# Attention output matmuls of all three mixers: paired issue order, MLA steps grouped by two, deeper score buffers and a full-width max transpose

A Trainium2 kernel in Tile, reviewed for correctness before it was run.

## The reference

~~~python
import functools
import jax, jax.numpy as jnp
from jax import lax
import numpy as np
D_MODEL = 1024
BATCH = 1
SEQ = 1024
DEPTH = 2
CHUNK = 64
Q_BLOCK = 128
MLA_HEADS = 8
MLA_NOPE = 64
MLA_ROPE = 32
MLA_V = 64
Q_LORA = 384
KV_LORA = 256
ROPE_THETA = 10000.0
SB_HEADS = 8
SB_DIM = 64
C_HEADS = 16
C_DIM = 64
LEFT_CHUNKS = 8
BAND = (LEFT_CHUNKS + 1) * CHUNK
REL_CLIP = 256
D_FF = -(-8 * D_MODEL // (3 * 256)) * 256
EVEN_IN = Q_LORA + KV_LORA + MLA_ROPE + 3 * SB_HEADS * SB_DIM
MIX_EVEN = MLA_HEADS * MLA_V + SB_HEADS * SB_DIM
MIX_ODD = C_HEADS * C_DIM
N_EVEN = (DEPTH + 1) // 2
N_ODD = DEPTH // 2
RMS_EPS = 1e-6
kernel_name = "hybrid_mla_stickbreak_chunkband_encoder"
def rms_norm(x, g):
    x32 = x.astype(jnp.float32)
    y = x32 * lax.rsqrt(jnp.mean(x32 * x32, axis=-1, keepdims=True) + RMS_EPS)
    return (y * g.astype(jnp.float32)).astype(x.dtype)
def rope_tables(seq, dim):
    pos = jnp.arange(seq, dtype=jnp.float32)
    inv_freq = ROPE_THETA ** (-jnp.arange(0, dim, 2, dtype=jnp.float32) / dim)
    ang = pos[:, None] * inv_freq[None, :]
    return jnp.cos(ang), jnp.sin(ang)
def apply_rope(x, cos, sin):
    half = x.shape[-1] // 2
    c, s = cos.astype(x.dtype), sin.astype(x.dtype)
    x1, x2 = x[..., :half], x[..., half:]
    return jnp.concatenate([x1 * c - x2 * s, x2 * c + x1 * s], axis=-1)
def swiglu(u, w_gate, w_up, w_down):
    return (jax.nn.silu(u @ w_gate) * (u @ w_up)) @ w_down
def mla_stick_breaking_mixer(u, w_in, g_cq, w_uq, g_ckv, w_ukv, w_out):
    bsz, seq, _ = u.shape
    proj = u @ w_in
    o1 = Q_LORA
    o2 = o1 + KV_LORA
    o3 = o2 + MLA_ROPE
    nb = SB_HEADS * SB_DIM
    c_q, c_kv, k_r = proj[..., :o1], proj[..., o1:o2], proj[..., o2:o3]
    q_b = proj[..., o3:o3 + nb].reshape(bsz, seq, SB_HEADS, SB_DIM)
    k_b = proj[..., o3 + nb:o3 + 2 * nb].reshape(bsz, seq, SB_HEADS, SB_DIM)
    v_b = proj[..., o3 + 2 * nb:].reshape(bsz, seq, SB_HEADS, SB_DIM)
    cos, sin = rope_tables(seq, MLA_ROPE)
    q_a = (rms_norm(c_q, g_cq) @ w_uq).reshape(bsz, seq, MLA_HEADS, MLA_NOPE + MLA_ROPE)
    q_a = jnp.concatenate([q_a[..., :MLA_NOPE],
                           apply_rope(q_a[..., MLA_NOPE:], cos[:, None, :], sin[:, None, :])], axis=-1)
    kv = (rms_norm(c_kv, g_ckv) @ w_ukv).reshape(bsz, seq, MLA_HEADS, MLA_NOPE + MLA_V)
    k_rope = apply_rope(k_r, cos, sin)
    k_a = jnp.concatenate([kv[..., :MLA_NOPE],
                           jnp.broadcast_to(k_rope[:, :, None, :], (bsz, seq, MLA_HEADS, MLA_ROPE))], axis=-1)
    v_a = kv[..., MLA_NOPE:]
    scale_a = (MLA_NOPE + MLA_ROPE) ** -0.5
    scale_b = SB_DIM ** -0.5
    outs_a, outs_b = [], []
    for blk in range(seq // Q_BLOCK):
        t0 = blk * Q_BLOCK
        kend = t0 + Q_BLOCK
        t_pos = t0 + jnp.arange(Q_BLOCK)[:, None]
        s_pos = jnp.arange(kend)[None, :]
        s_a = jnp.einsum('bqhd,bkhd->bhqk', q_a[:, t0:kend], k_a[:, :kend]).astype(jnp.float32) * scale_a
        chunk_ok = (s_pos // CHUNK) <= (t_pos // CHUNK)
        p_a = jax.nn.softmax(jnp.where(chunk_ok, s_a, -jnp.inf), axis=-1)
        outs_a.append(jnp.einsum('bhqk,bkhd->bqhd', p_a.astype(v_a.dtype), v_a[:, :kend]))
        z = jnp.einsum('bqhd,bkhd->bhqk', q_b[:, t0:kend], k_b[:, :kend]).astype(jnp.float32) * scale_b
        before = s_pos < t_pos
        log_keep = jnp.where(before, jax.nn.log_sigmoid(-z), 0.0)
        log_between = lax.cumsum(log_keep, axis=3, reverse=True) - log_keep
        w_b = jnp.where(before, jnp.exp(jax.nn.log_sigmoid(z) + log_between), 0.0)
        outs_b.append(jnp.einsum('bhqk,bkhd->bqhd', w_b.astype(v_b.dtype), v_b[:, :kend]))
    o_a = jnp.concatenate(outs_a, axis=1).reshape(bsz, seq, MLA_HEADS * MLA_V)
    o_b = jnp.concatenate(outs_b, axis=1).reshape(bsz, seq, SB_HEADS * SB_DIM)
    return jnp.concatenate([o_a, o_b], axis=-1) @ w_out
def chunk_band_mixer(u, w_qkv, rel_bias, w_out):
    bsz, seq, _ = u.shape
    n_chunks = seq // CHUNK
    qkv = (u @ w_qkv).reshape(bsz, n_chunks, CHUNK, 3, C_HEADS, C_DIM)
    q, k, v = qkv[:, :, :, 0], qkv[:, :, :, 1], qkv[:, :, :, 2]
    pad = ((0, 0), (LEFT_CHUNKS, 0), (0, 0), (0, 0), (0, 0))
    k_p = jnp.pad(k, pad)
    v_p = jnp.pad(v, pad)
    scores = jnp.concatenate(
        [jnp.einsum('bnqhd,bnkhd->bnhqk', q, k_p[:, i:i + n_chunks]) for i in range(LEFT_CHUNKS + 1)],
        axis=-1).astype(jnp.float32) * (C_DIM ** -0.5)
    q_in = jnp.arange(CHUNK)[:, None]
    j = jnp.arange(BAND)[None, :]
    rel = (LEFT_CHUNKS - j // CHUNK) * CHUNK + q_in - j % CHUNK
    bias = rel_bias[:, jnp.clip(rel, -REL_CLIP, REL_CLIP) + REL_CLIP]
    valid = (jnp.arange(n_chunks)[:, None] - LEFT_CHUNKS + j // CHUNK) >= 0
    scores = scores + bias.astype(jnp.float32)[None, None]
    p = jax.nn.softmax(jnp.where(valid[None, :, None, None, :], scores, -jnp.inf), axis=-1).astype(v.dtype)
    parts = [jnp.einsum('bnhqk,bnkhd->bnqhd', p[..., i * CHUNK:(i + 1) * CHUNK], v_p[:, i:i + n_chunks])
             for i in range(LEFT_CHUNKS + 1)]
    o = functools.reduce(jnp.add, parts)
    return o.reshape(bsz, seq, MIX_ODD) @ w_out
def setup_inputs(seed: int = 0) -> dict:
    key = jax.random.key(seed)
    ks = jax.random.split(key, 17)
    f32 = jnp.float32
    def nrm(k, shape, fan_in):
        return jax.random.normal(k, shape, f32) * (fan_in ** -0.5)
    def gain(k, shape):
        return 1.0 + 0.05 * jax.random.normal(k, shape, f32)
    return {
        "x": jax.random.normal(ks[0], (BATCH, SEQ, D_MODEL), f32),
        "ev_w_in": nrm(ks[1], (N_EVEN, D_MODEL, EVEN_IN), D_MODEL),
        "ev_g_cq": gain(ks[2], (N_EVEN, Q_LORA)),
        "ev_w_uq": nrm(ks[3], (N_EVEN, Q_LORA, MLA_HEADS * (MLA_NOPE + MLA_ROPE)), Q_LORA),
        "ev_g_ckv": gain(ks[4], (N_EVEN, KV_LORA)),
        "ev_w_ukv": nrm(ks[5], (N_EVEN, KV_LORA, MLA_HEADS * (MLA_NOPE + MLA_V)), KV_LORA),
        "ev_w_out": nrm(ks[6], (N_EVEN, MIX_EVEN, D_MODEL), MIX_EVEN),
        "od_w_qkv": nrm(ks[7], (N_ODD, D_MODEL, 3 * MIX_ODD), D_MODEL),
        "od_rel_bias": 0.1 * jax.random.normal(ks[8], (N_ODD, C_HEADS, 2 * REL_CLIP + 1), f32),
        "od_w_out": nrm(ks[9], (N_ODD, MIX_ODD, D_MODEL), MIX_ODD),
        "g_mix": gain(ks[10], (DEPTH, D_MODEL)),
        "g_ffn": gain(ks[11], (DEPTH, D_MODEL)),
        "w_gate": nrm(ks[12], (DEPTH, D_MODEL, D_FF), D_MODEL),
        "w_up": nrm(ks[13], (DEPTH, D_MODEL, D_FF), D_MODEL),
        "w_down": nrm(ks[14], (DEPTH, D_FF, D_MODEL), D_FF),
        "g_final": gain(ks[15], (D_MODEL,)),
    }
def reference(x, ev_w_in, ev_g_cq, ev_w_uq, ev_g_ckv, ev_w_ukv, ev_w_out,
              od_w_qkv, od_rel_bias, od_w_out, g_mix, g_ffn, w_gate, w_up, w_down, g_final):
    h = x
    for layer in range(DEPTH):
        u = rms_norm(h, g_mix[layer])
        if layer % 2 == 0:
            i = layer // 2
            h = h + mla_stick_breaking_mixer(u, ev_w_in[i], ev_g_cq[i], ev_w_uq[i],
                                             ev_g_ckv[i], ev_w_ukv[i], ev_w_out[i])
        else:
            i = layer // 2
            h = h + chunk_band_mixer(u, od_w_qkv[i], od_rel_bias[i], od_w_out[i])
        u = rms_norm(h, g_ffn[layer])
        h = h + swiglu(u, w_gate[layer], w_up[layer], w_down[layer])
    return rms_norm(h, g_final)
_drawn_inputs = setup_inputs
def setup_inputs(seed=0):
    import zlib
    import numpy as np
    out = dict(_drawn_inputs(seed))
    spreads = {}
    factors = {'ev_g_cq': 8.0, 'ev_g_ckv': 8.0, 'od_rel_bias': 31.517, 'g_ffn': 5.368}
    for name, (base, spread) in spreads.items():
        noise = np.random.default_rng([zlib.crc32(name.encode()), seed]).standard_normal(out[name].shape)
        drawn = base * np.exp(spread * noise) if base else spread * noise
        out[name] = __import__('jax').numpy.asarray(drawn.astype(out[name].dtype))
    for name, factor in factors.items():
        out[name] = (out[name] * factor).astype(out[name].dtype)
    return out
~~~

## The kernel before

This version passed the check below.

Parts that the change does not touch are left out, as marked.

~~~python
from collections import defaultdict
from contextlib import ExitStack, contextmanager
import numpy as np
import concourse.bass as bass
import concourse.tile as tile
from concourse import mybir
from concourse._compat import with_exitstack
F32 = mybir.dt.float32
F32R = mybir.dt.float32r
AF = mybir.ActivationFunctionType
ALU = mybir.AluOpType
AX = mybir.AxisListType
P = 128
S = 1024
D = 1024
KD = D // P
HALF = 512
FT = 22
GROUPS = [3, 3, 3, 2]
NEG = -(2.0 ** 100)
ZMAX = 88.0
MM_US = 0.216
HEAP = 60
LOADS = 4
AHEAD = 2
LAG = 2
TOGETHER = 4
G_MIX0, G_FFN0, G_MIX1, G_FFN1, G_FIN, G_CQ, G_CKV, G_N = 0, 8, 16, 24, 32, 40, 43, 45
MIX0_TEMPS = {"a": (4, 1024), "b": (3, 1024), "c": (4, 1024), "f": (3, 512)}
BAND_TEMPS = {"a": (6, 1024), "b": (2, 1024), "f": (2, 512), "bias": (3, 1280), "t": (2, 512), "y": (4, 512)}
FFN_TEMPS = {"vr": (4, 512), "vh": (3, 512), "vl": (3, 512), "s": (4, 512), "e": (8, 512), "x": (3, 512)}
HI, LO = 4, 3
class Stream:
    def __init__(self):
        self.h = [[], []]
        self.u = [([], []), ([], [])]
        self.acc = [None, None]
        self.r = [None, None]
        self.rc = [None, None]
        self.ops = {x: [] for x in ("11", "21", "22", "t1", "t2", "t3", "t4")}
class Weight:
    def __init__(self, parts, per=HALF):
        self.parts, self.per = parts, per
    def at(self, c, n):
        hi, lo = self.parts[c // self.per]
        cs = slice(c % self.per, c % self.per + n)
        return hi[:, cs], lo[:, cs]
class Pinned:
    def __init__(self, tc, eng):
        self.tc, self.eng = tc, eng
    def __getattr__(self, name):
        f = getattr(self.eng, name)
        return lambda *a, **k: self.tc.keep_in_program_order(f(*a, **k))
class PinnedCore:
    def __init__(self, tc):
        nc = tc.nc
        self.sync = nc.sync
        self.tensor, self.vector, self.scalar, self.gpsimd = (
            Pinned(tc, e) for e in (nc.tensor, nc.vector, nc.scalar, nc.gpsimd))
class Pair:
    def __init__(self, trunk, t, n, srcs):
        self.k, self.t, self.n = trunk, t, n
        self.srcs, self.raw, self.parts, self.home = srcs, {}, {}, {}
    def tile(self, x, part):
        home = self.home.get(x)
        if home is None:
# ... lines 67 to 81 left out
    def hi(self, x):
        t = self.tile(x, "h")
        self.parts[x] = [t, None]
        self.k.nc.scalar.copy(t[:, :self.n], self.raw[x][:, :self.n])
    def lo(self, x):
        t = self.tile(x, "l")
# ... lines 88 to 90 left out
class Seven:
    ORDER = "1256374"
    USES = {"1": ("11", "11"), "2": ("12", "21"), "5": ("s1", "t1"), "6": ("s2", "t2"), "3": ("s4", "22"),
# ... lines 94 to 114 left out
class Trunk:
    def __init__(self, ctx, tc, a):
        self.tc, self.nc, self.a = tc, tc.nc, a
        self.n = 0
        pool = lambda name, bufs, **k: ctx.enter_context(tc.tile_pool(name=name, bufs=bufs, **k))
        self.cp = pool("consts", 1)
        self.wp = pool("weights", 1)
        self.hp = pool("heap", HEAP)
        self.lp = pool("loads", LOADS)
        self.sp = pool("small", 4)
        pool("gap", 1).tile([P, 32], F32, name="gap")
# ... lines 126 to 133 left out
    def phase(self, name, temps):
        with self.tc.tile_pool(name=name, bufs=1) as self.tp:
            self.temps = temps
            yield
    def unit(self, dt=F32, shape=(P, HALF)):
        return self.hp.tile(list(shape), dt, tag="u", name=self.nm("u"))
    def load(self, src):
        t = self.lp.tile([P, HALF], F32, tag="ld", name=self.nm("ld"))
        self.nc.sync.dma_start(t, src)
        return t
    def tmp(self, role, dt=F32, shape=None):
# ... lines 145 to 147 left out
        return self.tp.tile(list(shape), dt, tag=role, bufs=bufs, name=self.nm(role))
    def bank(self):
        return self.ps.tile([P, HALF], F32, tag="mm", bufs=2, name=self.nm("mm"))
    def banks(self):
        return self.ps.tile([P, 2, HALF], F32, tag="z", bufs=2, name=self.nm("z"))
    def out_bank(self):
        return self.ps.tile([P, HALF], F32, tag="o", bufs=2, name=self.nm("o"))
    def load_consts(self):
        nc, a, cp = self.nc, self.a, self.cp
        self.g = cp.tile([P, G_N], F32, name="gains")
        nc.sync.dma_start(self.g, a["gains"])
        small = cp.tile([P, 48], F32, name="scalars")
        self.eps = small[:, 0:1]
        nc.vector.memset(self.eps, 1e-6)
        self.ones = cp.tile([P, P], F32, name="ones")
        nc.vector.memset(self.ones, 1.0)
        self.ident = cp.tile([P, P], F32, name="ident")
        nc.gpsimd.affine_select(out=self.ident, in_=self.ones, pattern=[[1, P]], compare_op=ALU.is_equal,
                                fill=0.0, base=0, channel_multiplier=-1)
        raw = self.tmp("f")
        nc.gpsimd.affine_select(out=raw[:, 0:P], in_=self.ones, pattern=[[-1, P]], compare_op=ALU.is_ge,
                                fill=0.0, base=0, channel_multiplier=1)
        nc.vector.memset(raw[:, P:2 * P], 1.0)
        nc.vector.memset(raw[:, 2 * P:], 0.0)
        self.masks = cp.tile([P, HALF], F32R, name="masks")
        nc.vector.tensor_copy(self.masks, raw)
        self.tri, self.carry_ones = self.masks[:, 0:P], self.masks[:, P:2 * P]
        self.zeros = self.masks[:, 2 * P:3 * P]
        self.maxes = [cp.tile([P, 2, 32], F32, name=f"maxes{i}") for i in range(2)]
        for m in self.maxes:
            nc.vector.memset(m, 0.0)
        self.negblk = small[0:4, 16:20]
        nc.vector.memset(self.negblk, -1.0)
        nc.gpsimd.affine_select(out=self.negblk, in_=self.negblk, pattern=[[1, 4]],
                                compare_op=ALU.is_equal, fill=0.0, base=0, channel_multiplier=-1)
    @contextmanager
    def pinned(self):
        nc, self.nc = self.nc, PinnedCore(self.tc)
        yield
        self.nc = nc
    def eng(self, e):
        return self.nc.gpsimd if e[0] == "p" else self.nc.vector
    def round_to(self, eng, hi, src):
        if eng[0] == "a":
            self.nc.scalar.copy(hi, src)
        else:
            self.eng(eng).tensor_copy(hi, src)
    def rest(self, eng, lo, src, hi):
        self.eng(eng).tensor_tensor(lo, src, hi.bitcast(F32), ALU.subtract)
    def split(self, src, hi, lo, eng_hi="act", eng_lo="pool"):
        self.round_to(eng_hi, hi, src)
        self.rest(eng_lo, lo, src, hi)
    def wtile(self, t, part, dt):
        if t:
            return self.tmp("v" + part, dt)
        return self.wp.tile([P, HALF], dt, tag="w" + part, bufs=4, name=self.nm("w" + part))
# ... lines 204 to 210 left out
    def weight(self, src, n=1024, eng_hi="act", eng_lo="pool", into=None, raws=None):
# ... lines 212 to 218 left out
        return Weight(parts)
    def mm3(self, out, wh, wl, xh, xl, first, last, onto=False):
        mm = self.nc.tensor.matmul
        mm(out, wh, xh, start=first, stop=False, skip_group_check=onto)
        mm(out, wh, xl, start=False, stop=False, skip_group_check=onto)
        mm(out, wl, xh, start=False, stop=last, skip_group_check=onto)
    def dense(self, out, w, x, ks, m=P):
        for i, k in enumerate(ks):
# ... lines 227 to 243 left out
    def rstd(self, acc, dim, ps=None):
        nc = self.nc
        n = acc.shape[-1]
        ps = (self.out_bank() if ps is None else ps)[:, :n]
        nc.tensor.matmul(ps, self.ones, acc, start=True, stop=True)
        l, r = (self.unit()[:, :n] for _ in range(2))
        nc.scalar.activation(l, ps, AF.Ln, bias=self.eps, scale=1.0 / dim)
# ... lines 251 to 256 left out
    def feed(self, s, hf, t, gi, eng="dve"):
# ... lines 258 to 263 left out
        s.acc[hf] = self.square_sum(s.acc[hf], t, eng)
    def close(self, s, hf, dim=D, columns=False):
        ps = self.out_bank()
        s.r[hf] = self.rstd(s.acc[hf], dim, ps)
        if columns:
            self.columns(s, hf, ps)
    def columns(self, s, hf, ps):
        nc = self.nc
        for b in range(4):
            nc.tensor.matmul(ps[:, b:b + 1], s.r[hf][0:1, b * P:(b + 1) * P], self.ones[0:1, 0:1],
                             start=True, stop=True)
        s.rc[hf] = self.sp.tile([P, 4], F32, tag="rc", name=self.nm("rc"))
        nc.vector.tensor_copy(s.rc[hf], ps[:, 0:4])
    def halves(self, tiles):
        return [tuple(t[:, c:c + HALF] for t in tiles) for c in (0, HALF)]
    def start(self, vts, proj):
# ... lines 280 to 318 left out
        events += [(7.9, root, 0), (10.2, put, 0), (15.2, root, 1), (99, put, 1)]
        for _, f, *args in sorted(events, key=lambda e: e[0]):
            f(*args)
        return s
    def spill(self, name):
        return [[self.dp.tile([P, HALF], F32, name=f"{name}{h}_{k}") for k in range(KD)] for h in range(2)]
    def out_loads(self, o_row, last, parts):
        for k in range(KD):
            if k != last:
                t, hi, lo = self.load(o_row[k]), self.unit(F32R), self.unit(F32R)
                self.split(t, hi, lo, "act", "pool" if k % 2 else "dve")
# ... lines 330 to 401 left out
    def hidden(self, layer, i, s, spill, at, after):
# ... lines 403 to 409 left out
        def put(p, t, ps):
            if p in "156":
                c = kept[p, t] = self.lp.tile([P, HALF], F32, tag="ld", name=self.nm("ld")) if p == "1" else self.tmp("e")
# ... lines 413 to 466 left out
        return sv
    def down(self, layer, i0, c, rnd, ops, total):
        nc, a = self.nc, self.a
        c0, n = 2 * i0 * P, c * P
# ... lines 471 to 474 left out
        def put(p, t, ps):
            m = 2 * (2 * rnd + t)
            h = total(*{"1": (0, m), "2": (0, m), "5": (1, m + 1), "7": (1, m + 1), "6": (1, m), "3": (1, m),
                        "4": (0, m + 1)}[p])
            nc.vector.tensor_tensor(h, ps, h, ALU.add)
# ... lines 480 to 482 left out
    def ffn(self, layer, s, rest, goff, h_d, parts, hold, done):
# ... lines 484 to 487 left out
        for i in range(npair):
            names = ("11", "21", "12", "22") if i >= plain else raws + ("t1", "t2", "t3", "t4")
            spill.append({x: [self.dp.tile([P, HALF], F32, name=f"f{layer}_{i}_{x}{e}")
                              for e in range(1 if i < plain and x in raws else 2)] for x in names})
        hs = [[None] * KD, [None] * KD]
        at, after = defaultdict(list), defaultdict(list)
        def total(hf, m):
            if hs[hf][m] is None:
                hs[hf][m] = self.unit()
# ... lines 497 to 504 left out
        for _ in range(KD):
            next(rest)
        with self.pinned():
            todo = [self.hidden(layer, i, s, spill, at, after) for i in range(npair)]
            prev, i0 = todo[-1], 0
            groups = []
            for c in GROUPS[:-1]:
                ops = {x: [] for x in s.ops}
                groups.append((prev, i0, c, ops))
                todo += [self.down(layer, i0, c, rnd, ops, total) for rnd in range(2)]
                prev, i0 = todo[-1], i0 + c
            steps = [(sv, p, t) for sv in todo for p in Seven.ORDER for t in range(2)]
# ... lines 517 to 522 left out
            for g, (before, j0, c, ops) in enumerate(groups):
                for p in Seven.ORDER:
                    x, n, n1 = Seven.USES[p][1], before.when[p, 1], before.when["1", 1]
                    for k in range(c):
# ... lines 527 to 532 left out
                        else:
                            after[n + 1].append(lambda i=i, x=x, ops=ops: ops[x].append(operand(i, x)))
            first = groups[0][0].when
            need = [x for m in (0, 4) for x in ((0, m), (0, m + 2), (1, m + 1), (1, m + 3), (1, m), (1, m + 2),
                                                (0, m + 1), (0, m + 3))]
            for n, who in enumerate(need):
                k = first["1", 0] - 4 if n < 4 else first[Seven.ORDER[n // 2 - 2], 1] + 2
                after[k].append(lambda who=who: total(*who))
            c = GROUPS[-1]
            last = {}
            for x, p in (("11", "1"), ("21", "2"), ("12", "5"), ("22", "6")):
                after[todo[-1].when[p, 1] + 2].append(
                    lambda x=x: last.update({x: [operand(i, x) for i in range(i0, i0 + c)]}))
            todo1 = self.blocks1(s, goff)
            after[0].append(lambda: next(todo1))
# ... lines 548 to 582 left out
        c0 = 2 * i0 * P
        h1 = [[[p[e] for x in "12" for p in last[f"{x}{hf + 1}"]] for e in range(2)] for hf in range(2)]
        wsrc = lambda m: a["w_down"][layer, m, :, c0:c0 + 2 * c * P]
        def add(w, hf, m, cs=slice(0, HALF)):
# ... lines 587 to 641 left out
    def flush(self):
        while self.pending:
# ... lines 644 to 648 left out
            self.pending = keep
    def weave(self, attn, total, fill, cost):
        done = spent = 0.0
        for w in attn:
            done += w
            while spent < cost * done / total:
                got = next(fill, None)
                if got is None:
                    break
                spent += got
        for _ in fill:
            pass
    def values(self, wsrc, s, kper, nk, ng, vts, hfs):
        nc = self.nc
        u = s.u
        ws = [self.weight(x, eng_lo="dve") for x in wsrc]
        ncol = ng * 256
        per = HALF // ncol
        for b0 in range(4 * hfs[0], 4 * hfs[-1] + 4, per):
            ps = self.bank()
            for k in range(nk):
                for b in range(per):
                    hf, r = divmod(b0 + b, 4)
                    ts = slice(r * P, (r + 1) * P)
                    wh, wl = ws[k // kper].at(k % kper * ncol, ncol)
                    self.mm3(ps[:, b * ncol:(b + 1) * ncol], u[hf][0][k][:, ts], u[hf][1][k][:, ts],
                             wh, wl, k == 0 and b == 0, k == nk - 1 and b == per - 1)
                    yield 3 * MM_US * ncol / HALF
            self.put_values(s, ps, b0, ncol, vts)
    def put_values(self, s, ps, b0, ncol, vts):
        for g in range(ncol // P):
            if b0 % 4 == 0:
                vts[g].append(self.unit(F32, (P, 4, P)))
            for b in range(b0, b0 + HALF // ncol):
                hf, r = divmod(b, 4)
                v, q = vts[g][hf][:, r, :], ps[:, (b - b0) * ncol + g * P:][:, :P]
                self.nc.scalar.activation(v, q, AF.Identity, scale=s.rc[hf][:, r:r + 1])
    def weighted(self, o, vt, j, w, cs, first, last):
        for e in range(2):
            rh = slice(64 * e, 64 * e + 64)
            self.nc.tensor.matmul(o[rh, cs], vt[j // 4][:, j % 4, rh], w[:, e, cs], start=first, stop=last)
    def sb_project(self, p, s, out):
        for i in range(2):
            w = self.weight(self.a["w_qkb"][2 * p + i], eng_hi="dve", eng_lo="dve")
            for hf in range(2):
                ps = self.bank()
                yield from self.dense(ps, w, s.u[hf], range(KD))
                self.sb_put(i, ps, s.r[hf], out)
    def sb_put(self, i, ps, r, out):
        nc = self.nc
        qq, kk, kl = out
        t = self.unit()
        nc.vector.scalar_tensor_tensor(t, ps, 1.0 if i else 0.125, r, ALU.mult, ALU.mult)
        x, y, l = (self.unit(F32R) for _ in range(3))
        move = lambda dst, rd, src, rs: nc.sync.dma_start(dst[rd, :].bitcast(F32), src[rs, :].bitcast(F32))
        up, down = slice(0, 64), slice(64, 128)
        if i:
            l = [l, self.unit(F32R)]
            self.round_to("act", x, t)
            for e, (rows, rest) in enumerate(((up, down), (down, up))):
                self.rest("dve", l[e][rows, :], t[rows, :], x[rows, :])
                nc.gpsimd.memset(l[e][rest, :].bitcast(F32), 0.0)
        else:
            self.split(t, x, l, "act", "dve")
        move(y, down, x, down)
        move(y, up, x if i else l, down)
        move(x, down, x if i else l, up)
        for e in range(2):
            (qq, kk)[i][e].append((x, y)[e])
        if i:
            kl.append(l)
    def sb_attend(self, p, proj, vt, o_d):
        for hf in range(2):
            st = {}
            for j in range(4 * hf + 3, -1, -1):
                self.sb_step(p, hf, j, proj, vt, st, o_d)
                yield 1.0 if j < 4 * hf else 1.0 - 0.244 * (j - 4 * hf)
    def sb_step(self, p, hf, j, proj, vt, st, o_d):
        nc = self.nc
        mm = nc.tensor.matmul
        qq, kk, kl = proj
        kh, r = divmod(j, 4)
# ... lines 731 to 736 left out
        def causal(t):
            nc.gpsimd.affine_select(out=t, in_=t, pattern=[[0, 2], [1, P]], compare_op=ALU.is_gt,
                                    fill=0.0, base=0, channel_multiplier=-1)
        def scores():
            z = self.banks()
            for e in range(2):
                mm(z[:, e, cs], kk[e][kh][:, ks], qq[e][hf][:, cs], start=True, stop=False)
                mm(z[:, e, cs], kl[kh][e][:, ks], qq[e][hf][:, cs], start=False, stop=True)
            zc, t = self.tmp("a"), self.tmp("b")
            nc.vector.tensor_scalar(zc[:, :, cs], z[:, :, cs], ZMAX, None, ALU.min)
# ... lines 747 to 756 left out
        def weights():
# ... lines 758 to 762 left out
            for e in range(2):
                mm(b[:, e, cs], self.tri, x["sh"][:, e, cs], start=True, stop=False)
            if not top:
                for e in range(2):
                    mm(b[:, e, cs], self.carry_ones, carry[:, e, cs], start=False, stop=False)
            for e in range(2):
                mm(b[:, e, cs], self.tri, x["sl"][:, e, cs], start=False, stop=True)
            if j > 0:
                nc.scalar.copy(carry[0:1, :, cs], b[0:1, :, cs])
# ... lines 772 to 778 left out
        def outputs():
            if top:
                st["o"] = self.out_bank()
                mm(st["o"], self.zeros, self.masks, start=True, stop=False)
            self.weighted(st["o"], vt, j, x["zc"], cs, False, j == 0)
            if j == 0:
                ot = self.tmp("f")
                nc.scalar.copy(ot, st["o"])
                nc.sync.dma_start(o_d[hf][4 + p], ot)
        idle = [lambda: None] * (LAG - 1)
        self.step(scores, *idle, weights, *idle, outputs)
    def mla_latent(self, tiles, s, raw):
        nc, a = self.nc, self.a
# ... lines 792 to 830 left out
    def mla_keys(self, p, s, out, role, hfs):
        nc, a = self.nc, self.a
        w = self.weight(a["w_uk"][p], 256)
        for hf in hfs:
            ps = self.bank()
            yield from self.dense(ps, w, s.u[hf], range(2))
            for e in range(2):
                rh = slice(64 * e, 64 * e + 64)
                hi, lo = self.unit(F32R), self.unit(F32R)
                t = self.tmp(role, F32, (P, HALF))
                nc.vector.tensor_tensor(t[0:64, :], ps[rh, :], s.r[hf][rh, :], ALU.mult)
                self.split(t[0:64, :], hi[0:64, :], lo[0:64, :])
                nc.sync.dma_start(hi[64:128, :].bitcast(F32), self.kc[hf][64:128, :])
                nc.sync.dma_start(lo[64:96, :].bitcast(F32), self.kc[hf][0:32, :])
                out[e].append((hi, lo))
    def mla_query(self, h, s, out, role, hfs):
        nc, a = self.nc, self.a
        w = self.weight(a["w_uq"][h], 384)
        for hf in hfs:
            ps = self.bank()
            yield from self.dense(ps, w, s.u[hf], range(3))
            t = self.tmp(role, F32, (P, HALF))
            self.rope(t, ps, self.cs[hf], 0)
            hi, lo = self.unit(F32R), self.unit(F32R)
            self.split(t[0:96, :], hi[0:96, :], lo[0:96, :])
            nc.sync.dma_start(hi[96:128, :].bitcast(F32), self.kc[hf][32:64, :])
            out.append((hi, lo))
    def mla_project(self, p, cq, ckv, out, role="c", hfs=(0, 1)):
        yield from self.mla_keys(p, ckv, out[1], role, hfs)
        for e in range(2):
            yield from self.mla_query(2 * p + e, cq, out[0][e], role, hfs)
    def neg_max_rows(self, m2, nh, dsts):
        nc = self.nc
        self.maxes.append(self.maxes.pop(0))
        m = self.maxes[0]
        nc.vector.reduce_max(m[:, :, 0:4], m2[:, :, :, :nh], axis=AX.X)
        mt = self.banks()
        nc.tensor.matmul(mt[0:36, 0, 0:P], m.rearrange("p a b -> p (a b)")[:, 0:36], self.ident, start=True, stop=True)
        for e in range(2):
            nc.vector.tensor_tensor(dsts[e].rearrange("p (a b) -> p a b", a=4),
                                    mt[32 * e:32 * e + 4, 0, None, 0:P].to_broadcast([4, 4, P]),
                                    self.negblk[:, :, None].to_broadcast([4, 4, P]), ALU.mult)
    def mla_max(self, hf, proj):
        nc = self.nc
        qs, ks = proj
        m2 = self.sp.tile([P, 2, 4, 2], F32, tag="m2", name=self.nm("m2"))
        for r in range(4):
            for kh in range(hf + 1):
                n = HALF if kh < hf else (r + 1) * P
                kr = 96 if kh < hf else 104
                z = self.banks()
                for e in range(2):
                    nc.tensor.matmul(z[:, e, :n], qs[e][hf][0][0:kr, r * P:(r + 1) * P],
                                     ks[e][kh][0][0:kr, :n], start=True, stop=True)
                nc.vector.reduce_max(m2[:, :, r, kh], z[:, :, :n], axis=AX.X)
            yield
        self.neg_max_rows(m2, hf + 1, [qs[e][hf][0][96:100, :] for e in range(2)])
        yield
    def soft_step(self, lag, scores, cs, st, vt, j, first, last, dest):
        x = {}
        def front():
            ex = x["ex"] = self.tmp("a")
            scores(ex)
            if first:
                st["ex"] = ex
            else:
                old = st["ex"]
                if "esum" not in st:
                    st["esum"] = self.tmp("b")
                    if cs.start:
                        self.nc.scalar.copy(st["esum"][:, :, 0:cs.start], old[:, :, 0:cs.start])
                else:
                    old = st["esum"]
                self.eng("dve" if dest[2] else "pool").tensor_tensor(st["esum"][:, :, cs], old[:, :, cs], ex[:, :, cs],
                                                                     ALU.add)
        def back():
            if first:
                st["o"] = self.out_bank()
            self.weighted(st["o"], vt, j, x["ex"], cs, first, last)
            if last:
                self.soft_finish(st["o"], st["esum"], *dest)
        self.step(front, *[lambda: None] * (lag - 1), back)
    def soft_finish(self, o, esum, row, k, keep):
        nc = self.nc
        den = self.banks()[:, 0, :]
        for e in range(2):
            nc.tensor.matmul(den[64 * e:64 * e + 64, :], self.ones[:, 0:64], esum[:, e, :], start=True, stop=True)
        r, ot = self.tmp("f"), self.tmp("f")
        nc.scalar.activation(r, den, AF.Ln)
        nc.scalar.activation(r, r, AF.Exp, scale=-1.0)
        nc.vector.scalar_tensor_tensor(den, den, -1.0, r, ALU.mult, ALU.mult)
        nc.vector.scalar_tensor_tensor(r, den, 2.0, r, ALU.add, ALU.mult)
        nc.vector.tensor_tensor(ot, o, r, ALU.mult)
        if keep:
            hi, lo = self.unit(F32R), self.unit(F32R)
            self.split(ot, hi, lo, "dve", "dve")
            row[k] = (hi, lo)
        else:
            nc.sync.dma_start(row[k], ot)
    def mla_attend(self, p, hf, proj, vt, o_d):
        nc = self.nc
        mm = nc.tensor.matmul
        qs, ks = proj
        st = {}
        nj = 4 * hf + 4
        for j in range(nj):
            kh, r = divmod(j, 4)
            bs = slice(r * P, (r + 1) * P)
            diag = kh == hf
            cs = slice(r * P if diag else 0, HALF)
            kr = 104 if diag else 100
            def scores(ex, kh=kh, bs=bs, cs=cs, kr=kr):
                z = self.banks()
                for e in range(2):
                    qh, ql = qs[e][hf]
                    kth, ktl = ks[e][kh]
                    mm(z[:, e, cs], kth[0:kr, bs], qh[0:kr, cs], start=True, stop=False)
                    mm(z[:, e, cs], kth[0:96, bs], ql[0:96, cs], start=False, stop=False)
                    mm(z[:, e, cs], ktl[0:96, bs], qh[0:96, cs], start=False, stop=True)
                nc.scalar.activation(ex[:, :, cs], z[:, :, cs], AF.Exp, scale=96 ** -0.5)
            self.soft_step(2 * LAG, scores, cs, st, vt, j, j == 0, j == nj - 1, (o_d[hf], p, p == 3))
            yield 1.0 if not diag else 1.0 - 0.25 * r
    def band_project(self, p, s, out, hfs=(0, 1)):
        nc, a = self.nc, self.a
        for i in range(2):
            w = self.weight(a["w_qk1"][2 * p + i], eng_hi="dve", eng_lo="dve" if p == 0 else "pool")
            for hf in hfs:
                ps = self.bank()
                yield from self.dense(ps, w, s.u[hf], range(KD))
                t = self.tmp("t")
                nc.vector.scalar_tensor_tensor(t, ps, 1.0 if i else 0.125, s.r[hf], ALU.mult, ALU.mult)
                for e in range(2):
                    x, y = self.unit(F32R), self.tmp("y", F32R) if i and e == 0 else self.unit(F32R)
                    rh = slice(64 * e, 64 * e + 64)
                    rl = slice(64 - 64 * e, 128 - 64 * e)
                    self.split(t[rh, :], x[rh, :], (x[rl, :], y[0:64, :])[i == 0], "act", "dve")
                    if i == 0:
                        nc.sync.dma_start(x[rl, :].bitcast(F32), x[rh, :].bitcast(F32))
                    else:
                        nc.scalar.copy(y[0:64, :], t[rh, :])
                        nc.gpsimd.memset(y[64:68, :].bitcast(F32), 1.0)
                    out[i][e].append((x, y))
    def band_bias(self, p, name):
        nc, a = self.nc, self.a
        t = self.tmp("bias", F32, (P, 2, 640))
        for e in range(2):
            nc.sync.dma_start(t[:, e, :], a[name][2 * p + e])
        nc.gpsimd.memset(t[64:128, :, 0:64], NEG)
        nc.gpsimd.memset(t[0:64, :, 576:640], NEG)
        return t
    def band_max(self, hf, proj, tq):
        nc = self.nc
        qs, ks = proj
        m2 = self.sp.tile([P, 2, 4, 2], F32, tag="m2", name=self.nm("m2"))
        for r in range(4):
            i = 4 * hf + r
            for kh in range(hf + 1):
# ... lines 988 to 993 left out
                for e in range(2):
                    nc.tensor.matmul(z[:, e, :n], qs[e][hf][0][:, r * P:(r + 1) * P], ks[e][kh][0][:, k0:k0 + n],
                                     start=True, stop=True)
                for e in range(2):
                    nc.vector.tensor_tensor_reduce(out=z[:, e, :n], in0=z[:, e, :n], in1=tq[:, e, y0:y0 + n],
# ... lines 999 to 1002 left out
        yield
    def band_attend(self, p, hf, proj, tk, vt, o_d):
        nc = self.nc
        mm = nc.tensor.matmul
        qs, ks = proj
        st = {}
        order = [0, 1, 2, 3] if hf == 0 else [3, 4, 5, 6, 7, 2, 1, 0]
        for n, j in enumerate(order):
# ... lines 1011 to 1014 left out
            xs = slice((i0 - j) * P, (i1 - j + 1) * P)
            def scores(ex, kh=kh, bs=bs, cs=cs, xs=xs):
                z = self.banks()
                for e in range(2):
                    mm(z[:, e, cs], ks[e][kh][0][:, bs], qs[e][hf][0][:, cs], start=True, stop=False)
                    mm(z[:, e, cs], ks[e][kh][1][0:68, bs], qs[e][hf][1][0:68, cs], start=False, stop=True)
                nc.vector.tensor_tensor(ex[:, :, cs], z[:, :, cs], tk[:, :, xs], ALU.add)
                nc.scalar.activation(ex[:, :, cs], ex[:, :, cs], AF.Exp)
            self.soft_step(LAG + 1 + TOGETHER - 1 - n % TOGETHER, scores, cs, st, vt, j, n == 0, n == len(order) - 1, (o_d[hf], p, p == 7))
            yield 1.0 - 0.25 * (3 - i1 + i0)
    def with_max(self, steps, maxes, skip, every=1):
        for n, w in enumerate(steps):
            if n >= skip and (n - skip) % every == 0:
                next(maxes, None)
            yield w
        for _ in maxes:
            pass
    def chain(self, *gens):
# ... lines 1033 to 1040 left out
    def mixer0(self, h_d):
        nc, a = self.nc, self.a
        o_d = self.spill("o0_")
        out = Stream()
        ks = [4, 5, 6, 7, 0, 1, 2, 3]
        half = lambda hf, *e: self.out_half(hf, a["w_out0"], o_p[hf], lambda hf, m: a["x"][hf, m], ks, out, h_d, *e)
        with self.phase("mix0", MIX0_TEMPS):
            self.load_consts()
            vts = [[] for _ in range(4)]
# ... lines 1050 to 1066 left out
            for p in range(4):
# ... lines 1068 to 1073 left out
                else:
                    fill, cost = prepare(), 73.0
                self.weave(self.ending(self.sb_attend(p, proj, vts[p], o_d)) if p == 3 else
                           self.sb_attend(p, proj, vts[p], o_d), 9.24, fill, cost)
                proj = nxt
            for p in range(4):
                nxt = ([[], []], [[], []])
                first, second = (self.mla_attend(p, hf, mla, va[p], o_d) for hf in range(2))
                top = lambda hf: self.mla_max(hf, mla)
                if p < 3:
                    att = self.chain(self.with_max(first, top(1), 0), self.with_max(second, self.mla_max(0, nxt), 4))
                    fill, cost = self.mla_project(p + 1, cq, ckv, nxt), 13.0
                    if p == 2:
                        fill, cost = self.mla_project(3, cq, ckv, nxt, "c", [0]), 8.0
                    self.weave(att, 7.0, fill, cost)
                else:
                    o_p = [[None] * KD, [None] * KD]
                    first = self.with_max(first, self.out_loads(o_d[0], 3, o_p[0]), 0)
                    second = self.with_max(second, self.out_loads(o_d[1], 3, o_p[1]), 0)
                    fill = self.chain(self.mla_project(3, cq, ckv, mla, "c", [1]), self.free(top(1)))
                    self.weave(self.ending(first), 2.5, fill, 4.0)
                    o_p[0][3] = o_d[0][3]
                    self.weave(self.ending(second), 6.5, half(0), 41.5)
                    o_p[1][3] = o_d[1][3]
                mla = nxt
        return out, half(1, 1)
    def mixer1(self, u, h_d, h2_d):
        a = self.a
        o_d = self.spill("o1_")
        out = Stream()
        half = lambda hf, *e: self.out_half(hf, a["w_out1"], o_p[hf], lambda hf, m: h_d[hf][m], list(range(KD)), out,
                                            h2_d, *e)
        with self.phase("band", BAND_TEMPS):
            vts = [[] for _ in range(8)]
            vgen = lambda g, hf: self.values([a["w_v1"][2 * g], a["w_v1"][2 * g + 1]], u, 4, KD, 1,
# ... lines 1109 to 1115 left out
            for p in range(8):
# ... lines 1117 to 1122 left out
                def late(p=p, nxt=nxt):
                    nonlocal tqn, tkn
                    tqn, tkn = self.band_bias(p + 1, "bias_q"), self.band_bias(p + 1, "bias_k")
                    yield from self.band_max(0, nxt, tqn)
                first, second = (self.band_attend(p, hf, proj, tk, vts[p], o_d) for hf in range(2))
                top = self.band_max(1, proj, tq)
                if p < 7:
                    self.weave(self.chain(self.with_max(first, top, 1), self.with_max(second, late(), 4)), 6.8,
                               fill, cost)
                else:
                    o_p = [[None] * KD, [None] * KD]
                    first = self.with_max(first, self.out_loads(o_d[0], 7, o_p[0]), 0)
                    second = self.with_max(second, self.out_loads(o_d[1], 7, o_p[1]), 0)
                    fill = self.chain(self.band_project(7, u, proj, [1]), self.free(top))
                    self.weave(self.ending(first), 2.5, fill, 8.0)
                    o_p[0][7] = o_d[0][7]
                    self.weave(self.ending(second), 5.0, half(0), 41.5)
                    o_p[1][7] = o_d[1][7]
                proj, tq, tk = nxt, tqn, tkn
        return out, half(1, 1)
    def run(self):
# ... lines 1144 to 1148 left out
        def to_mixer1(hf, m):
# ... lines 1150 to 1152 left out
            if m == KD - 1:
                self.close(nxt, hf, columns=True)
        with self.phase("ffn0", FFN_TEMPS):
            self.ffn(0, s, rest, G_FFN0, h_d, [(hf, slice(0, HALF)) for hf in range(2)], False, to_mixer1)
        s, rest = self.mixer1(nxt, h1_d, h2_d)
        parts = [(0, slice(0, HALF)), (1, slice(0, HALF // 2)), (1, slice(HALF // 2, HALF))]
# ... lines 1159 to 1171 left out
        def to_out(n, m):
# ... lines 1173 to 1178 left out
            if n == len(parts) - 1 and m == KD - 1:
                finish(n)
        with self.phase("ffn1", FFN_TEMPS):
            self.ffn(1, s, rest, G_FFN1, h2_d, parts, True, to_out)
@with_exitstack
def tile_trunk(ctx: ExitStack, tc: tile.TileContext, a):
    Trunk(ctx, tc, a).run()
def _ktiles(w, cols):
# ... lines 1187 to 1258 left out
def kernel(**inputs):
# ... lines 1260 to 1265 left out
    for name, arr in arrays.items():
        feed[f"in_{name}"] = arr
        args[name] = nc.dram_tensor(f"in_{name}", arr.shape, mybir.dt.from_np(arr.dtype), kind="ExternalInput").ap()
    args["y"] = nc.dram_tensor("out_y", (2, KD, P, HALF), F32, kind="ExternalOutput").ap()
# ... lines 1270 to 1275 left out
~~~

## The change

The change keeps the two head matmuls of each attention-output step next to each other on the TensorEngine. They write different 64-partition column halves of one bank, so the two can overlap in the array. Each second matmul is tied behind the first with `issue_after` and raised with `high_priority`, and MLA steps are taken two at a time (`MLA_TOGETHER`) so that four such matmuls run in a row. The `"a"` pool of the first mixer grows to hold the exponentials that now wait longer, and the row-max transpose becomes a full 128-column matmul with the heads at rows 0 and 64.

~~~diff
--- before.py
+++ after.py
@@ -23,11 +23,13 @@
 HEAP = 60
 LOADS = 4
 AHEAD = 2
 LAG = 2
+TOP = 100000
 TOGETHER = 4
+MLA_TOGETHER = 2
 G_MIX0, G_FFN0, G_MIX1, G_FFN1, G_FIN, G_CQ, G_CKV, G_N = 0, 8, 16, 24, 32, 40, 43, 45
-MIX0_TEMPS = {"a": (4, 1024), "b": (3, 1024), "c": (4, 1024), "f": (3, 512)}
+MIX0_TEMPS = {"a": (7, 1024), "b": (3, 1024), "c": (4, 1024), "f": (3, 512)}
 BAND_TEMPS = {"a": (6, 1024), "b": (2, 1024), "f": (2, 512), "bias": (3, 1280), "t": (2, 512), "y": (4, 512)}
 FFN_TEMPS = {"vr": (4, 512), "vh": (3, 512), "vl": (3, 512), "s": (4, 512), "e": (8, 512), "x": (3, 512)}
 HI, LO = 4, 3
 class Stream:
@@ -172,9 +174,9 @@
         self.masks = cp.tile([P, HALF], F32R, name="masks")
         nc.vector.tensor_copy(self.masks, raw)
         self.tri, self.carry_ones = self.masks[:, 0:P], self.masks[:, P:2 * P]
         self.zeros = self.masks[:, 2 * P:3 * P]
-        self.maxes = [cp.tile([P, 2, 32], F32, name=f"maxes{i}") for i in range(2)]
+        self.maxes = [cp.tile([P, 2, 64], F32, name=f"maxes{i}") for i in range(2)]
         for m in self.maxes:
             nc.vector.memset(m, 0.0)
         self.negblk = small[0:4, 16:20]
         nc.vector.memset(self.negblk, -1.0)
@@ -682,12 +684,20 @@
             for b in range(b0, b0 + HALF // ncol):
                 hf, r = divmod(b, 4)
                 v, q = vts[g][hf][:, r, :], ps[:, (b - b0) * ncol + g * P:][:, :P]
                 self.nc.scalar.activation(v, q, AF.Identity, scale=s.rc[hf][:, r:r + 1])
-    def weighted(self, o, vt, j, w, cs, first, last):
-        for e in range(2):
+    def joined(self, make, *args):
+        with self.tc.high_priority(offset=TOP), self.tc.issue_after(self.joint.ins):
+            self.joint = make(*args)
+    def weighted(self, o, vt, j, w, cs, first, last, join=False):
+        def head(e):
             rh = slice(64 * e, 64 * e + 64)
-            self.nc.tensor.matmul(o[rh, cs], vt[j // 4][:, j % 4, rh], w[:, e, cs], start=first, stop=last)
+            return self.nc.tensor.matmul(o[rh, cs], vt[j // 4][:, j % 4, rh], w[:, e, cs], start=first, stop=last)
+        if join:
+            self.joined(head, 0)
+        else:
+            self.joint = head(0)
+        self.joined(head, 1)
     def sb_project(self, p, s, out):
         for i in range(2):
             w = self.weight(self.a["w_qkb"][2 * p + i], eng_hi="dve", eng_lo="dve")
             for hf in range(2):
@@ -864,12 +874,12 @@
         self.maxes.append(self.maxes.pop(0))
         m = self.maxes[0]
         nc.vector.reduce_max(m[:, :, 0:4], m2[:, :, :, :nh], axis=AX.X)
         mt = self.banks()
-        nc.tensor.matmul(mt[0:36, 0, 0:P], m.rearrange("p a b -> p (a b)")[:, 0:36], self.ident, start=True, stop=True)
+        nc.tensor.matmul(mt[:, 0, 0:P], m.rearrange("p a b -> p (a b)"), self.ident, start=True, stop=True)
         for e in range(2):
             nc.vector.tensor_tensor(dsts[e].rearrange("p (a b) -> p a b", a=4),
-                                    mt[32 * e:32 * e + 4, 0, None, 0:P].to_broadcast([4, 4, P]),
+                                    mt[64 * e:64 * e + 4, 0, None, 0:P].to_broadcast([4, 4, P]),
                                     self.negblk[:, :, None].to_broadcast([4, 4, P]), ALU.mult)
     def mla_max(self, hf, proj):
         nc = self.nc
         qs, ks = proj
@@ -885,9 +895,9 @@
                 nc.vector.reduce_max(m2[:, :, r, kh], z[:, :, :n], axis=AX.X)
             yield
         self.neg_max_rows(m2, hf + 1, [qs[e][hf][0][96:100, :] for e in range(2)])
         yield
-    def soft_step(self, lag, scores, cs, st, vt, j, first, last, dest):
+    def soft_step(self, lag, scores, cs, st, vt, j, first, last, dest, join=False):
         x = {}
         def front():
             ex = x["ex"] = self.tmp("a")
             scores(ex)
@@ -905,17 +915,19 @@
                                                                      ALU.add)
         def back():
             if first:
                 st["o"] = self.out_bank()
-            self.weighted(st["o"], vt, j, x["ex"], cs, first, last)
+            self.weighted(st["o"], vt, j, x["ex"], cs, first, last, join)
             if last:
                 self.soft_finish(st["o"], st["esum"], *dest)
         self.step(front, *[lambda: None] * (lag - 1), back)
     def soft_finish(self, o, esum, row, k, keep):
         nc = self.nc
         den = self.banks()[:, 0, :]
-        for e in range(2):
-            nc.tensor.matmul(den[64 * e:64 * e + 64, :], self.ones[:, 0:64], esum[:, e, :], start=True, stop=True)
+        def total(e):
+            return nc.tensor.matmul(den[64 * e:64 * e + 64, :], self.ones[:, 0:64], esum[:, e, :], start=True, stop=True)
+        self.joint = total(0)
+        self.joined(total, 1)
         r, ot = self.tmp("f"), self.tmp("f")
         nc.scalar.activation(r, den, AF.Ln)
         nc.scalar.activation(r, r, AF.Exp, scale=-1.0)
         nc.vector.scalar_tensor_tensor(den, den, -1.0, r, ALU.mult, ALU.mult)
@@ -947,9 +959,9 @@
                     mm(z[:, e, cs], kth[0:kr, bs], qh[0:kr, cs], start=True, stop=False)
                     mm(z[:, e, cs], kth[0:96, bs], ql[0:96, cs], start=False, stop=False)
                     mm(z[:, e, cs], ktl[0:96, bs], qh[0:96, cs], start=False, stop=True)
                 nc.scalar.activation(ex[:, :, cs], z[:, :, cs], AF.Exp, scale=96 ** -0.5)
-            self.soft_step(2 * LAG, scores, cs, st, vt, j, j == 0, j == nj - 1, (o_d[hf], p, p == 3))
+            self.soft_step(2 * LAG + MLA_TOGETHER - 1 - j % MLA_TOGETHER, scores, cs, st, vt, j, j == 0, j == nj - 1, (o_d[hf], p, p == 3), j % MLA_TOGETHER > 0)
             yield 1.0 if not diag else 1.0 - 0.25 * r
     def band_project(self, p, s, out, hfs=(0, 1)):
         nc, a = self.nc, self.a
         for i in range(2):
~~~

## The check

The check is the build for the chip, then a run in the instruction-level simulator with its race detector on. The run must end, and the outputs must be finite and agree with the reference within bounds. The ways it can end:

A. it passes
B. a data race: two accesses to the same memory (SBUF, PSUM or DRAM) that nothing orders, a PSUM bank conflict among them
C. a semaphore race: a wait that different increments can meet, or an increment or clear that is not ordered with a wait and can change what the wait sees
D. deadlock or hang: instructions wait on each other for ever, whether the build finds the cycle, the simulator stops, or the run times out
E. NaN or inf turns up in an output or on the way
F. wrong values: finite, but they differ from the reference by more than the check allows
G. a read of memory that was never written or still holds another tile's data, or an access out of bounds
H. the build refuses the kernel: no space, an operand or instruction that the hardware rules do not allow, or a check of the builder such as low-precision accumulation
I. the chip stops the program with an error

## The review, before the run

**Lag and pairing.** The MLA lag is `2 * LAG + MLA_TOGETHER - 1 - j % MLA_TOGETHER`, which is 5 for even j and 4 for odd j. If the front of an even j runs at step s, its back runs at s+5. The front of j+1 runs at s+1 and its back also at s+5. Both backs therefore fall in one step. The older one must go first, and the band mixer already depends on this: its first back creates `st["o"]` for three others of the same step.

`nj` is 4 or 8, so no pair crosses a generator, and `last` always lands on an odd j.

**`self.joint`.** With `join` true, the handle must be head 1 of step j-1. Only `weighted` and `soft_finish` set it. `soft_finish` runs only after the odd, last back, and the next back has j = 0 with `join` false, which resets the handle. The stick-breaking steps are flushed by `ending` at p == 3, before MLA begins. No use comes before an assignment.

**Ordering edges.** Each edge goes from a later PE matmul to an earlier one on the same engine, so it points forward in program order, and such edges alone cannot close a cycle. Data dependencies on `ex`, `vt` and the bank are still tracked. Priority only chooses among ready instructions.

The raised matmuls are never the first write of a tile. `head(0)` with `first`, the zeroing matmul, or `total(0)` takes the slot at normal priority.

**Slots of `"a"`.** At step s+5, exponentials s to s+4 are live, plus the new one if the front goes first. The peak is 6 against 7 slots. Stick-breaking keeps its distance of 4 steps and had 4 slots before.

**Other tags.**
- `esum` lives from the front of j = 1 to the finish. The finish is on an odd j with lag 4, as before, so two are live against 3 slots.
- `va[p][0]` is last read at j = 3 and `va[p][1]` at j = 7, both odd. Heap lifetimes do not move.
- The `o` bank opens one step later and closes at the same step, so two slots suffice.

**PSUM bits.** The heads write partitions 0–63 and 64–127, which are separate quadrants. The Trainium skill's PSUM page says that `first_mm` clears per bank and quadrant, so the start of one head does not disturb the other. For MLA, j = 0 covers all 512 columns, because `cs` starts at 0 in both halves. Accumulation order within each head is unchanged.

**Row maxima.** `maxes` is `[P, 2, 64]` and fully memset to zero. `reduce_max` fills columns 0–3 of each head. The flattened operand is 128 by 128, so `mt[:, 0, 0:P]` is written on all partitions. Row 64e+r holds block r of head e, matching `mt[64 * e:64 * e + 4, ...]`. The start partitions 0 and 64 are legal. Only `self.negblk` is an SBUF input, so the two-SBUF-input quadrant hazard on the skill's VectorE page does not arise. The band's calls go through the same function.

**Space.** Per partition, the mix0 temps grow from 50 KiB to 28+12+16+6 = 62 KiB. The band phase uses 24+8+4+15+4+8 = 63 KiB and already fitted, and phases do not overlap. The two `maxes` tiles add 512 bytes that also count in the band phase. Heap, loads, weights and temps are large there, and the remaining margin cannot be read from the visible code.

**API.** `self.joint.ins` needs a matmul handle with `.ins`. The mixers run outside `pinned()`, so the plain engine returns it.

**Numerics.** No dtype or summation order changes.

The place that deserves the least trust is the 512 extra constant bytes in the fullest phase, followed by how the scheduler treats the large priority offset.

Chances: A 83%, B 2%, C 1%, D 4%, E 1%, F 2%, G 1%, H 5%, I 1%.

Forecast: A

## The result

The version passed the check. It also gave the right result on a Trainium2 chip.

## Which parts matter

Each of these was run through the same check:

- the change without its part at lines 916 to 951 (from `for e in range(2):`) of the kernel before: passed the check

## Why

The check and the chip run accept the whole change. The only partial run leaves out lines 916 to 951, which hold the paired denominators and the MLA lag line. That version also passed. So the head pairing, the seven slots and the wider transpose hold without the grouping by two, and with it. No run shows a failing neighbour, so the slips below come from reading the code and were not run.

**The joint chain.** `with self.tc.high_priority(offset=TOP), self.tc.issue_after(self.joint.ins):` reads the old handle before `self.joint = make(*args)` replaces it. Each edge therefore points to a matmul traced earlier on the same engine, and such edges alone cannot form a cycle. For MLA, j = 0 has `j % MLA_TOGETHER > 0` false, so `head(0)` starts a fresh chain. For j = 1 the flag is true, and head 0 is chained behind head 1 of j = 0. Setting `join` on even j instead would order head 0 of a generator's first step behind unrelated earlier work.

**The grouping.** Lags 5 and 4 put the backs of j = 0 and j = 1 in the same step, number 5. The older must run first, because it executes `st["o"] = self.out_bank()`. The order inside a step is set by lines left out. The band mixer already needed it, with lags from 6 down to 3 for n = 0 to 3, and it passed before. Because `nj` is 4 or 8, the last j is odd and keeps lag 4, so `soft_finish` falls at the same step as before.

**Score slots.** At step 4 the exponentials of j = 0 to 4 are all waiting, which is five tiles. At step 5, if the new front comes before the backs, there are six. `"a": (7, 1024)` covers both. The former four slots would be short by the count in code order. Whether reordering would have rescued that, or the build would have found a deadlock, was not run.

**One bank, two heads.** `o[rh, cs]` gives head 0 partitions 0–63 and head 1 partitions 64–127. These are different quadrants, so the `start` of one leaves the written-bits of the other alone. In MLA, j = 0 has `cs` from 0 to 512, so both heads set every column before narrower steps add to it. Output regions shared between steps remain tracked data dependencies; the added edges only narrow the order. The terms and the accumulation chains are unchanged.

**Row maxima.** Three edits must agree. `cp.tile([P, 2, 64], F32, ...)` places head 1 at flattened column 64. The matmul takes all 128 columns, so rows 64–67 of `mt` are written. The reads start at `64 * e`. Keeping `[:, 0:36]` together with `mt[0:36, 0, 0:P]` would leave rows 64–67 unwritten. Keeping `32 * e` would read rows made from zeroed columns, so head 1 would get a maximum of zero and lose its protection against overflow in `Exp`. The existing `nc.vector.memset(m, 0.0)` covers the larger tile, so the unused columns are defined.

**Space.** The two `maxes` tiles grow by 256 bytes per partition each, and the temporaries of the first mixer by 12 KiB. The build accepted this; the remaining margin is not shown.

The evidence does not settle whether the pairs really issue next to each other or overlap in the array, nor whether the large priority offset helps. No timing is shown.

## On a chip

A simulator pass leaves open how the silicon treats two matmuls of different column tiles that are in flight into one PSUM bank. The PSUM page of the Trainium skill quotes the vendor as allowing this on disjoint partitions, and the right result on a Trainium2 chip agrees. Whether the overlap occurred and what it saves rests on nothing shown.

## The review in hindsight

The forecast was right. The deciding step was the lag arithmetic: "5 for even j and 4 for odd j", both backs at s+5, with the older one first because the band mixer already relies on it. From there the review could argue that, where `join` is true, `self.joint` holds head 1 of step j-1, and that the waiting exponentials peak at 6 against 7 slots.

The row-max paragraph also closed its case by checking the tile width, the matmul width and the read offset together.

The peak count stands, but one point is left out. The review counts slots only at step s+5 and never asks whether the former four would have been enough. Five tiles wait at step s+4 whichever way the step is ordered, so the pool growth belongs with the longer lag. "Priority only chooses among ready instructions" is stated without a quoted line, though the result does not contradict it. The 512 constant bytes, named as least trusted, turned out to fit.

## What to carry to other kernels

When a change delays the consumer of a tile, count the tiles waiting at each step, including steps where no consumer runs, and compare the peak with the tag's slots. When a packed layout moves, check the producer's width, the rows the matmul writes and the reader's offset as one set. For an added order edge, check that its target is traced earlier on the same engine, and which earlier instruction a stored handle names on the first trip.
